# A change to a kernel

A Trainium2 kernel in raw Bass for eight cores. Each change is traced through the code before it is run; then its result is given, and at the end why.

## The inputs

From the reference program:

~~~python
D_MODEL = 1024
BATCH = 8
SEQ = 4096
DEPTH = 1
N_META = 16
SWA_HEADS = 8
SWA_KV_HEADS = 2
SWA_HEAD_DIM = 64
SWA_WIDTH = SWA_HEADS * SWA_HEAD_DIM
SWA_KV_WIDTH = SWA_KV_HEADS * SWA_HEAD_DIM
WINDOW = 128
GLA_HEADS = 4
GLA_WIDTH = D_MODEL - SWA_WIDTH
GLA_V_DIM = GLA_WIDTH // GLA_HEADS
GLA_K_DIM = GLA_V_DIM // 2
GLA_K_WIDTH = GLA_HEADS * GLA_K_DIM
GLA_GATE_RANK = 16
GLA_TAU = 16.0
GLA_CHUNK = 64
D_FF = ((8 * D_MODEL + 3 * 256 - 1) // (3 * 256)) * 256
LN_EPS = 1e-5
RMS_EPS = 1e-6
ALPHA = (2.0 * DEPTH) ** 0.25
BETA = (8.0 * DEPTH) ** -0.25
IN_SPLITS = (SWA_WIDTH, SWA_KV_WIDTH, SWA_KV_WIDTH,
             GLA_K_WIDTH, GLA_K_WIDTH, GLA_WIDTH,
             GLA_WIDTH, GLA_GATE_RANK)
D_IN = int(sum(IN_SPLITS))
NEG_INF = -1e30
def setup_inputs(seed: int = 0) -> dict:
    key = jax.random.key(seed)
    ks = jax.random.split(key, 20)
    f32 = jnp.float32
    nrm = lambda k, shape, s: jax.random.normal(k, shape, dtype=f32) * s
    col_scale = np.ones((D_IN,), dtype=np.float32)
    off = np.concatenate([[0], np.cumsum(IN_SPLITS)])
    col_scale[off[2]:off[3]] = BETA
    col_scale[off[5]:off[6]] = BETA
    return {
        "x": nrm(ks[0], (BATCH, SEQ, D_MODEL), 1.0),
        "meta_tokens": nrm(ks[1], (N_META, D_MODEL), 1.0),
        "ln_in_g": 1.0 + nrm(ks[2], (D_MODEL,), 0.02),
        "ln_in_b": nrm(ks[3], (D_MODEL,), 0.02),
        "w_in": nrm(ks[4], (DEPTH, D_MODEL, D_IN), D_MODEL ** -0.5) * jnp.asarray(col_scale),
        "b_in": nrm(ks[5], (DEPTH, D_IN), 0.02),
        "w_gate_lr2": nrm(ks[6], (DEPTH, GLA_GATE_RANK, GLA_K_WIDTH), GLA_GATE_RANK ** -0.5),
        "b_gate_lr2": nrm(ks[7], (DEPTH, GLA_K_WIDTH), 0.1),
        "attn_sinks": nrm(ks[8], (DEPTH, SWA_HEADS), 0.5),
        "gla_norm_g": 1.0 + nrm(ks[9], (DEPTH, GLA_V_DIM), 0.02),
        "w_out": nrm(ks[10], (DEPTH, D_MODEL, D_MODEL), BETA * D_MODEL ** -0.5),
        "ln1_g": 1.0 + nrm(ks[11], (DEPTH, D_MODEL), 0.02),
        "ln1_b": nrm(ks[12], (DEPTH, D_MODEL), 0.02),
        "w_ffn_gate": nrm(ks[13], (DEPTH, D_MODEL, D_FF), D_MODEL ** -0.5),
        "w_ffn_up": nrm(ks[14], (DEPTH, D_MODEL, D_FF), D_MODEL ** -0.5),
        "w_ffn_down": nrm(ks[15], (DEPTH, D_FF, D_MODEL), BETA * D_FF ** -0.5),
        "ln2_g": 1.0 + nrm(ks[16], (DEPTH, D_MODEL), 0.02),
        "ln2_b": nrm(ks[17], (DEPTH, D_MODEL), 0.02),
    }
~~~

## The kernel

This version passes the check below. Parts that the changes do not touch are left out, as marked.

~~~python
import numpy as np
from contextlib import ExitStack
import ml_dtypes
import concourse.bass as bass
import concourse.mybir as mybir
from concourse.bass_utils import run_bass_kernel_spmd
F32 = mybir.dt.float32
BF16 = mybir.dt.bfloat16
AF = mybir.ActivationFunctionType
ALU = mybir.AluOpType
D = 1024
NM = 16
DFF = 2816
NFC = DFF // 128
ALPHA = 2.0 ** 0.25
LN_EPS = 1e-5
RMS_EPS = 1e-6
TB = 512
LN8 = float(np.log(0.125))
NS = 5
NWI, NWD = 9, 11
C_TRI, C_Q, C_K, C_QG, C_KG, C_GLR, C_GN, C_SINK, C_NH, C_EPS = 0, 128, 136, 138, 140, 142, 143, 144, 152, 156
NC32 = 160
B_ID, B_CUR, B_PREV, B_ONE, B_ONEM = 0, 128, 256, 384, 448
NC16 = 512
V_GLA, V_SWA, V_R = 0, 512, 640
def host_consts():
# ... lines 28 to 42 left out
    for h in range(8):
        qrows[0, h, :] = slopes[h]
        qrows[1, h, :] = -slopes[h] * np.tile(a, TB // 128)
# ... lines 46 to 48 left out
    kb[0, :, :] = np.tile(a, 5)[None, :]
# ... lines 50 to 57 left out
    return c
def front_steps(b):
    s = [(("k", b, 0), 3.5), (("vs", b, 0), 2.0), (("gl", b, 0), 1.8)]
    s += [(("q", b, h), 1.8) for h in range(4)]
    s += [(("lg", b, 0), 1.0), (("lg", b, 1), 1.0), (("sp", b, 0), 0.0)]
    s += [(("q", b, 4), 1.8), (("q", b, 5), 1.8)]
    s += [(("cu", b, 0), 1.0), (("cu", b, 1), 1.0)]
    s += [(("q", b, 6), 1.8), (("q", b, 7), 1.8)]
    s += [(("qg", b, 0), 1.8), (("qg", b, 1), 1.8), (("kg", b, 0), 1.8), (("kg", b, 1), 1.8)]
    s += [(("vg", b, 0), 3.6), (("vg", b, 1), 3.6), (("rg", b, 0), 3.6), (("rg", b, 1), 3.6)]
    return s
def tile_steps(b, j):
    half = ("half", 0, 0)
    s = [("sc", b, 2 * j), half, ("kt", b, j), ("am", b, j), half]
    s += [("ot", b, j - 1)] if j > 0 else []
    s += [half, ("pv", b, 2 * j), half]
    s += [("op", b, j - 1), ("n1", b, j - 1)] if j > 0 else []
    s += [("sc", b, 2 * j + 1), half]
    s += [("m1", b, j - 1)] if j > 0 else []
    s += [("o", b, j), half, half, ("pv", b, 2 * j + 1), ("og", b, j), half]
    return s
def end_steps(b, nblk, dn):
    nxt = b + 1 < nblk
    d = [[dn[n]] if dn else [] for n in range(22)]
    n0 = lambda kind, j: [(kind, b + 1, j)] if nxt else []
    s = [("c1", b, 0), ("c1", b, 1)] + d[0] + [("ot", b, 3)] + d[1] + d[2] + [("op", b, 3), ("n1", b, 3)]
    s += d[3] + [("t1", b, 0)] + d[4] + [("m1", b, 3), ("c1", b, 2)] + d[5] + [("t1", b, 1)] + n0("ln", 0) + d[6] + d[7]
    s += [("c1", b, 3), ("t1", b, 2)] + n0("m0", 0) + d[8] + d[9] + n0("c0", 0) + [("t1", b, 3)] + d[10] + n0("ln", 1)
    s += d[11] + n0("t0", 0) + d[12] + n0("m0", 1) + d[13] + n0("c0", 1) + n0("ln", 2) + d[14] + n0("t0", 1)
    s += d[15] + n0("m0", 2) + n0("ln", 3) + d[16] + n0("c0", 2) + d[17] + n0("m0", 3) + d[18] + n0("t0", 2)
    s += d[19] + n0("c0", 3) + d[20] + d[21] + n0("t0", 3)
    return s
def first_order(nblk):
    casts = [("cf", 0, i) for i in range(NFC + NWD)]
    order = [("set", 0, 0), ("ml", 0, 0), ("lo", 0, 0), ("ln", 0, 0), ("m0", 0, 0), ("ln", 0, 1), ("m0", 0, 1), ("c0", 0, 0),
             ("t0", 0, 0), ("ln", 0, 2), ("m0", 0, 2), ("c0", 0, 1), ("t0", 0, 1), ("ln", 0, 3), ("m0", 0, 3), ("c0", 0, 2),
             ("t0", 0, 2), ("c0", 0, 3), ("t0", 0, 3)]
    steps = [step for step, _ in front_steps(0)]
    steps += [("xl", 1, j) for j in range(4)] if nblk > 1 else []
    for j in range(4):
        steps += [step for step in tile_steps(0, j) if step[0] != "half"]
    steps += end_steps(0, nblk, None)
    for n, step in enumerate(steps):
        order.append(step)
        if n >= 20 and n % 5 == 0:
            order += casts[:1]
            casts = casts[1:]
    return order, casts
def spread(order, casts):
    out, n, need = [], 0, {("gu", i): ("cf", 0, i) for i in range(NFC)}
    need.update({("wd", i): ("cf", 0, NFC + i) for i in range(NWD)})
    for step in order:
        kind, b, i = step
        if kind in ("gg", "gp", "dn"):
            c = need[CHUNK[kind](i)]
            while c in casts:
                out.append(casts.pop(0))
        out.append(step)
        n += 1 if n or kind == "gg" else 0
        if casts and n and n % 2 == 0:
            out.append(casts.pop(0))
    return out
def step_order(nblk):
    order, casts = first_order(nblk)
    for b in range(nblk):
        if b == 1:
            order = spread(order, casts)
        halves = [(kind, b, f) for f in range(NFC) for kind in ("gg", "gp")]
        dn = [("dn", b, i) for i in range(22)]
        norms = [(kind, b - 1, j) for j in range(4) for kind in ("n2", "m2")] if b > 0 else []
        if b + 1 == nblk:
            for n, step in enumerate(halves + dn):
                order += [step] + (norms[:1] if n % 3 == 2 else [])
                norms = norms[1:] if n % 3 == 2 else norms
            continue
        order += [halves.pop(0), halves.pop(0)]
        front = front_steps(b + 1)
        total, at, early = sum(w for _, w in front), 0.0, 10
        for n, (step, w) in enumerate(front):
            order.append(step)
            at += w
            order += norms[:1]
            norms = norms[1:]
            while early > max(0.0, 10 - 10 * at / total):
                order.append(halves.pop(0))
                early -= 1
        order += [("xl", b + 2, j) for j in range(4)] if b + 2 < nblk else []
        for j in range(4):
            for step in tile_steps(b + 1, j):
                order.append(halves.pop(0) if step[0] == "half" else step)
        order += halves + end_steps(b + 1, nblk, dn)
    order += [(kind, nblk - 1, j) for j in range(4) for kind in ("n2", "m2")]
    return order if nblk > 1 else spread(order, casts)
CHUNK = {"k": lambda i: ("wi", 0), "vs": lambda i: ("wi", 0), "q": lambda i: ("wi", 1 + i // 4), "qg": lambda i: ("wi", 3),
         "kg": lambda i: ("wi", 4), "vg": lambda i: ("wi", 5 + i), "rg": lambda i: ("wi", 7 + i), "gg": lambda i: ("gu", i),
         "gp": lambda i: ("gu", i),
         "dn": lambda i: ("wd", i // 2)}
NBANK = {"lo": 1, "k": 2, "vs": 1, "gl": 1, "lg": 1, "cu": 1, "q": 1, "qg": 1, "kg": 1, "vg": 2, "rg": 2, "kt": 1, "am": 1,
         "o": 2, "ot": 1, "op": 2, "t0": 1, "t1": 1, "sc": 3, "pv": 1}
NBANK_META = {"k": 1, "vs": 1, "gl": 1, "lg": 1, "cu": 1, "kg": 2, "vg": 1, "rg": 1}
def weight_plan(order):
    number, chunks, last = {}, [], []
    for step in order:
        kind, b, i = step
        if kind in CHUNK:
# ... lines 163 to 170 left out
    return number, chunks, last
def bank_plan(order):
    banks, n = {}, 0
    for step in order:
        kind, b, i = step
        k = NBANK.get(kind, 0)
        if kind in NBANK_META and b == 0 and (kind not in ("lg", "cu", "kg") or i == 1) and (kind != "rg" or i == 0):
            k += NBANK_META[kind]
        banks[step] = [(n + m) % 4 for m in range(k)]
        n += k
    return banks
def numbered(order, kinds):
    return {step: n for n, step in enumerate(s for s in order if s[0] in kinds)}
class Waits:
    def __init__(self, engine):
        self.engine, self.met = engine, {}
    def wait_ge(self, s, v):
        if v > self.met.get(s.name, 0):
            self.engine.wait_ge(s, v)
            self.met[s.name] = v
def build(nblk):
    S = nblk * TB
    nc = bass.Bass("TRN2", target_bir_lowering=False, dynamic_dma_scratch_size=4096)
    di = lambda n, s, d=F32: nc.dram_tensor(n, s, d, kind="ExternalInput").ap()
# ... lines 195 to 197 left out
    w_in = di("w_in", [NWI, 128, 2048])
    w_glr = di("w_glr", [128, 128])
# ... lines 200 to 209 left out
    out = nc.dram_tensor("out", [S, D], F32, kind="ExternalOutput").ap()
    wi_s = nc.dram_tensor("wi_s", [NWI, 128, 2048], BF16).ap()
    gu_s = nc.dram_tensor("gu_s", [NFC, 128, 2048], BF16).ap()
    wd_s = nc.dram_tensor("wd_s", [NWD, 128, 2048], BF16).ap()
    order = step_order(nblk)
# ... lines 215 to 218 left out
    for step, n in numbered(order, ("t0", "t1")).items():
        assert htn[("c" + step[0][1],) + step[1:]] == n
    wslot = lambda step: wnum[(step[1],) + CHUNK[step[0]](step[2])]
    tok = lambda b, j: 4 * (b % 3) + j
    with ExitStack() as es:
        sb = lambda n, s, d: es.enter_context(nc.sbuf_tensor(n, s, d))
        WS = [sb(f"WS{i}", [128, 2048], BF16) for i in range(NS)]
        W_OUT = sb("W_OUT", [128, 8, D], BF16)
        WGL = sb("WGL", [128, 8, 16], BF16)
        LNC = sb("LNC", [128, 6, D], F32)
        BTOK = sb("BTOK", [128, 1152], F32)
# ... lines 230 to 232 left out
        TOK = [sb(f"TOK{i}", [128, D], F32) for i in range(12)]
        HB = [sb(f"HB{i}", [128, D], BF16) for i in range(2)]
        HT0 = sb("HT0", [128, 8, TB], BF16)
        HMT = sb("HMT", [128, 8, 16], BF16)
        HT1 = sb("HT1", [128, 8, TB], BF16)
        QST = sb("QST", [67, 8, TB], BF16)
        KST = sb("KST", [67, 2, 640], BF16)
        VS = sb("VS", [128, 5, 128], BF16)
        KMT = sb("KMT", [67, 2, 32, 16], BF16)
        VM = sb("VM", [33, 2, 64], BF16)
        PT = sb("PT", [128, 2, TB], BF16)
        PTM = sb("PTM", [33, 2, TB], BF16)
        RDEN = sb("RDEN", [128, 256], F32)
        AT = sb("AT", [128, NFC, TB], BF16)
        SGF = sb("SGF", [128, TB], F32)
        GLR = sb("GLR", [32, TB], F32)
        GLRM = sb("GLRM", [32, 16], F32)
        GE = sb("GE", [128, 4, 256], F32)
        G32 = sb("G32", [128, 4, TB], F32)
        EBL = sb("EBL", [128, 2, 2, 4], F32)
        QTZ = sb("QTZ", [128, 4, TB], BF16)
        KTT = sb("KTT", [128, 2, TB], BF16)
        VG = sb("VG", [128, 4, TB], BF16)
        KH = sb("KH", [128, 2, 128], BF16)
        AM = sb("AM", [128, 4, 128], BF16)
        U = sb("U", [128, 2, 128], F32)
        SBF = sb("SBF", [128, 2, 128], BF16)
        OGB = sb("OGB", [128, TB], BF16)
        OST = sb("OST", [128, 4, TB], BF16)
        OGT = sb("OGT", [128, 4, TB], BF16)
        SQJ = sb("SQJ", [128, TB], BF16)
        SS = sb("SS", [128, 2, 4], F32)
        LNS = [sb(f"LNS{i}", [128, 16], F32) for i in range(4)]
        PB = [es.enter_context(nc.psum_tensor(f"PB{i}", [128, 512], F32)) for i in range(8)]
        PH = [p[:].bitcast(BF16) for p in PB]
        EB1 = G32[:, 0:2, :]
        EB2 = G32[:, 2:4, :]
        TH = [GE[:, 2 * i:2 * i + 2, :] for i in range(2)]
        WX = [AT[:, 4 * i:4 * i + 4, :].rearrange("p a b -> p (a b)") for i in range(4)]
        WOF = TOK[8:12]
        HM = HT1[:].rearrange("p a b -> p (a b)").bitcast(F32)
        XM = HM[0:16, 0:1024]
        GEM = HM[0:16, 1024:1280]
        EB2M = HM[:, 1280:1312].rearrange("p (k t) -> p k t", k=2)
        KTM = HM[:, 1312:1328].bitcast(BF16).rearrange("p (k t) -> p k t", k=2)
        KHM = HM[0:16, 1328:1456].bitcast(BF16)
        VGM = HM[0:16, 1456:1712].bitcast(BF16)
        IDB = C16[:, B_ID:B_ID + 128]
        TRI = C32[:, C_TRI:C_TRI + 128]
        MCUR = C16[:, B_CUR:B_CUR + 128]
        MPREV = C16[:, B_PREV:B_PREV + 128]
        bias = lambda c, rows=slice(0, 128): C32[rows, c:c + 1]
        sem = lambda n: es.enter_context(nc.semaphore(n))
        m_ln0, m_lnc, m_c16, m_c32, m_wg2, m_aug, m_btok, m_wgl, m_wout, m_wof = (
            sem(n) for n in ("m_ln0", "m_lnc", "m_c16", "m_c32", "m_wg2", "m_aug", "m_btok", "m_wgl", "m_wout", "m_wof"))
        m_x = [sem(f"m_x{i}") for i in range(12)]
        m_out = [sem(f"m_out{i}") for i in range(12)]
        m_ws = [sem(f"m_ws{i}") for i in range(NS)]
        m_cast = [sem(f"m_cast{i}") for i in range(6)]
        m_wc = [sem(f"m_wc{i}") for i in range(NWI)]
        m_wb = [sem(f"m_wb{i}") for i in range(NWI)]
        m_meta = sem("m_meta")
        (p_meta, p_ht, p_k, p_vs, p_gl, p_lg, p_cu, p_q, p_qg, p_kg, p_vg, p_rg, p_kt, p_a, p_o, p_u, p_ot, p_op,
         p_sc, p_pv, p_gu, p_dn) = (sem(n) for n in (
            "p_meta", "p_ht", "p_k", "p_vs", "p_gl", "p_lg", "p_cu", "p_q", "p_qg", "p_kg", "p_vg", "p_rg", "p_kt", "p_a",
            "p_o", "p_u", "p_ot", "p_op", "p_sc", "p_pv", "p_gu", "p_dn"))
        (a_set, a_meta, a_hb, a_ht, a_kp, a_k, a_glr, a_ge, a_sp, a_cu, a_q, a_tg, a_kh, a_sq, a_ot, a_pt, a_ptm, a_sg) = (
            sem(n) for n in ("a_set", "a_meta", "a_hb", "a_ht", "a_kp", "a_k", "a_glr", "a_ge", "a_sp", "a_cu", "a_q", "a_tg", "a_kh",
                             "a_sq", "a_ot", "a_pt", "a_ptm", "a_sg"))
        (d_set, d_meta, d_ls, d_lv, d_lt, d_lo, d_vp, d_vs, d_qg, d_kg, d_vg, d_r, d_rg, d_am, d_u, d_sbf, d_og, d_rd, d_ost,
         d_h1, d_sg, d_at, d_hr) = (sem(n) for n in (
            "d_set", "d_meta", "d_ls", "d_lv", "d_lt", "d_lo", "d_vp", "d_vs", "d_qg", "d_kg", "d_vg", "d_r", "d_rg", "d_am", "d_u",
            "d_sbf", "d_og", "d_rd", "d_ost", "d_h1", "d_sg", "d_at", "d_hr"))
        g_set, g_rs, g_se, g_ss, g_pt = (sem(n) for n in ("g_set", "g_rs", "g_se", "g_ss", "g_pt"))
        NDSET = 5
        ncast = lambda name, i: {"gu": 0, "wd": NFC}[name] + i
        block = es.enter_context(nc.Block())
        @block.sync
        def _(sp):
            on = Waits(sp)
            def load_weights(n):
                b, name, i = wchunks[n]
                if n >= NS:
                    kind, lb, li = wlast[n - NS]
                    if n < 2 * NS:
                        on.wait_ge(m_wb[n - NS], 16)
                    if kind in ("vs", "kg") and lb == 0:
                        on.wait_ge(p_meta, {"vs": 3, "kg": 8}[kind])
                    elif kind == "vs":
                        on.wait_ge(p_vs, lb + 1)
# ... lines 323 to 344 left out
            for step in order:
# ... lines 346 to 359 left out
                elif kind == "xl":
# ... lines 361 to 365 left out
                    t = 4 * b + i
                    sp.dma_start(out=TOK[s][:], in_=x[t * 128:(t + 1) * 128, :]).then_inc(m_x[s], 16)
                elif kind in CHUNK and b == 0 and CHUNK[kind](i) == ("wi", kept):
                    c = kept
                    on.wait_ge(m_wc[c], 16)
                    sp.dma_start(out=wi_s[c], in_=WS[c][:] if c < NS else WX[c - NS]).then_inc(m_wb[c], 16)
                    kept += 1
                    if kept == 8:
# ... lines 374 to 380 left out
            for s in range(12):
                on.wait_ge(m_out[s], 16 * ((nblk - 1 - s // 4) // 3 + 1))
        @block.gpsimd
        def _(pool):
            on = Waits(pool)
            def cast(c, o, a):
                if c >= 6:
                    on.wait_ge(m_cast[c % 6], 16 * (c // 6))
                pool.dma_start(out=o, in_=a).then_inc(m_cast[c % 6], 16)
            for step in order:
                kind, b, i = step
                T = 4 * b + i
                if kind == "set":
                    on.wait_ge(m_x[1], 16)
                    for c in range(NS):
                        pool.dma_start(out=WS[c][:], in_=w_in[c]).then_inc(m_wc[c], 16)
                        if c == 0:
                            pool.dma_start(out=WGL[:].rearrange("p k n -> p (k n)"), in_=w_glr).then_inc(m_wgl, 16)
                    for c in range(NS, NWI):
                        pool.dma_start(out=WX[c - NS], in_=w_in[c]).then_inc(m_wc[c], 16)
                    pool.dma_start(out=W_OUT[:, 0:4, :].rearrange("p k n -> p (k n)"), in_=w_out[0]).then_inc(m_wout, 16)
                elif kind == "cf":
                    if i < NFC:
                        cast(i, gu_s[i], w_gu[i])
                    else:
                        cast(i, wd_s[i - NFC], w_fd[i - NFC])
                elif kind in ("ml", "ln", "n1", "n2"):
                    n = lnn[step]
                    L = LNS[n % 4][0:16] if kind == "ml" else LNS[n % 4]
                    on.wait_ge(m_c32, 16)
                    on.wait_ge(d_lv, n + 1)
                    pool.tensor_tensor(out=L[:, 14:15], in0=L[:, 14:15], in1=C32[0:L.shape[0], C_NH:C_NH + 1],
                                       op=ALU.pow).then_inc(g_rs, 1)
                elif kind == "m2":
                    s = tok(b, i)
                    on.wait_ge(d_lo, lnn[("n2", b, i)] + 1)
                    pool.dma_start(out=out[T * 128:(T + 1) * 128, :], in_=TOK[s][:]).then_inc(m_out[s], 16)
                elif kind == "sc":
                    n = 8 * b + i
                    n0 = 2 * n - min(n, 2)
                    nt = 1 if n < 2 else 2
                    for t, m in ((0, MCUR), (1, MPREV))[:nt]:
                        on.wait_ge(m_c16, 16)
                        on.wait_ge(a_pt, n0 + t + 1)
                        v = PT[:, t, :].rearrange("p (g q) -> p g q", g=4)
                        pool.tensor_tensor(out=v, in0=v, in1=m.unsqueeze(1).broadcast_to([128, 4, 128]),
                                           op=ALU.mult).then_inc(g_pt, 1)
                elif kind == "og":
                    on.wait_ge(a_sq, T + 1)
                    pool.tensor_tensor(out=SS[:, T % 2, :], in0=SS[:, T % 2, :], in1=C32[:, C_EPS:C_EPS + 4],
                                       op=ALU.add).then_inc(g_se, 1)
                    on.wait_ge(g_se, T + 1)
                    pool.tensor_tensor(out=SS[:, T % 2, :], in0=SS[:, T % 2, :], in1=C32[:, C_NH:C_NH + 4],
                                       op=ALU.pow).then_inc(g_ss, 1)
        @block.tensor
        def _(pe):
            on = Waits(pe)
            freed = {}
            def bank(k, s, v):
                if k in freed:
                    on.wait_ge(*freed[k])
                freed[k] = (s, v)
                return PB[k]
            def weights(step):
                kind, b, i = step
                if (b,) + CHUNK[kind](i) not in wnum:
                    c = CHUNK[kind](i)[1]
                    on.wait_ge(m_wc[c], 16)
                    return WX[c - NS]
                n = wslot(step)
                if n < NS:
                    on.wait_ge(m_wc[n], 16)
                    return WS[n]
                on.wait_ge(m_ws[n % NS], 16 * (n // NS))
                return WS[n % NS]
            def mm_group(o, pairs):
                n = len(pairs)
                for idx, (l, r) in enumerate(pairs):
                    ins = pe.matmul(o, lhsT=l, rhs=r, start=(idx == 0), stop=(idx == n - 1))
                return ins
            for step in order:
                kind, b, i = step
                T = 4 * b + i
# ... lines 464 to 475 left out
                elif kind in ("t0", "t1"):
# ... lines 477 to 480 left out
                    for kk in range(8):
                        ins = pe.transpose(out=PH[bk[0]][:, kk * 128:(kk + 1) * 128], in_=HB[n % 2][:, kk * 128:(kk + 1) * 128],
                                           identity=IDB)
                    ins.then_inc(p_ht, 1)
                elif kind == "k":
                    W = weights(step)
# ... lines 487 to 490 left out
                    if b == 0:
                        on.wait_ge(a_meta, 2)
                        o = bank(bk[2], a_meta, 4)
                        for k in range(2):
                            ins = mm_group(o[0:64, k * 16:(k + 1) * 16],
                                           [(W[:, kk * 256 + 64 * k:kk * 256 + 64 * k + 64], HMT[:, kk, :]) for kk in range(8)])
                        ins.then_inc(p_meta, 1)
                elif kind == "vs":
                    W = weights(step)
# ... lines 500 to 504 left out
                    if b == 0:
                        o = bank(bk[1], d_meta, 1)
                        mm_group(o[0:16, 0:128], [(HMT[:, kk, :], W[:, kk * 256 + 128:kk * 256 + 256])
                                                  for kk in range(8)]).then_inc(p_meta, 1)
                elif kind == "gl":
                    on.wait_ge(m_wgl, 16)
                    o = bank(bk[0], a_glr, b + 1)
                    mm_group(o[0:16, :], [(WGL[:, kk, :], HT0[:, kk, :]) for kk in range(8)]).then_inc(p_gl, 1)
                    if b == 0:
                        o = bank(bk[1], a_meta, 5)
                        mm_group(o[0:16, 0:16], [(WGL[:, kk, :], HMT[:, kk, :]) for kk in range(8)]).then_inc(p_meta, 1)
                elif kind == "lg":
                    on.wait_ge(m_wg2, 16)
                    on.wait_ge(a_glr, b + 1)
                    on.wait_ge(d_set, NDSET)
                    o = bank(bk[0], a_ge, 2 * b + i + 1)
                    for m in range(2):
                        ins = pe.matmul(o[:, m * 256:(m + 1) * 256], lhsT=GLR[:, (2 * i + m) * 128:(2 * i + m + 1) * 128],
                                        rhs=WG2[:, :], start=True, stop=True)
                    ins.then_inc(p_lg, 1)
                    if b == 0 and i == 1:
                        on.wait_ge(a_meta, 5)
                        o = bank(bk[1], a_meta, 6)
                        pe.matmul(o[0:16, 0:256], lhsT=GLRM[:, :], rhs=WG2[:, :], start=True, stop=True).then_inc(p_meta, 1)
                elif kind == "cu":
                    on.wait_ge(m_c32, 16)
# ... lines 531 to 536 left out
                    if b == 0 and i == 1:
                        on.wait_ge(a_meta, 7)
                        o = bank(bk[1], a_meta, 9)
                        for p in range(2):
                            ins = pe.matmul(o[:, p * 16:(p + 1) * 16], lhsT=GEM[:, p * 128:(p + 1) * 128], rhs=TRI[0:16, 0:16],
                                            start=True, stop=True)
                        ins.then_inc(p_meta, 1)
                elif kind == "q":
                    W = weights(step)
# ... lines 546 to 548 left out
                elif kind in ("qg", "kg"):
                    W = weights(step)
                    o = bank(bk[0], d_qg if kind == "qg" else d_kg, 2 * b + i + 1)
                    mm_group(o[:, :], [(W[:, kk * 256 + 128 * i:kk * 256 + 128 * i + 128], HT0[:, kk, :])
                                       for kk in range(8)]).then_inc(p_qg if kind == "qg" else p_kg, 1)
                    if kind == "kg" and b == 0 and i == 1:
                        o = bank(bk[1], d_meta, 2)
# ... lines 556 to 564 left out
                elif kind in ("vg", "rg"):
                    W = weights(step)
# ... lines 567 to 650 left out
                elif kind == "pv":
# ... lines 652 to 658 left out
                    onem = C16[0:33, B_ONEM:B_ONEM + 64]
                    on.wait_ge(g_pt, n0 + (2 if t > 0 else 1))
                    on.wait_ge(a_ptm, n + 1)
                    on.wait_ge(d_vs, b + 1)
                    on.wait_ge(d_meta, 1)
                    on.wait_ge(d_set, NDSET)
                    pb = bank(bk[0], d_ost, n + 1)
                    for hf in range(2):
# ... lines 667 to 671 left out
                    for hf in range(2):
# ... lines 673 to 676 left out
                        ins = pe.matmul(o, lhsT=onem, rhs=ptm[:, :, hf, :], start=False, stop=True)
                    ins.then_inc(p_pv, 1)
                elif kind == "gg":
                    n = b * NFC + i
                    W = weights(step)
                    on.wait_ge(a_ht, htn[("c1", b, 3)] + 1)
                    o = bank(4 + 2 * (i % 2), d_sg, n + 1)
                    mm_group(o[:, :], [(W[:, kk * 128:(kk + 1) * 128], HT1[:, kk, :]) for kk in range(8)]).then_inc(p_gu, 1)
                elif kind == "gp":
                    n = b * NFC + i
                    W = weights(step)
                    o = bank(5 + 2 * (i % 2), d_at, n + 1)
                    mm_group(o[:, :], [(W[:, 1024 + kk * 128:1024 + (kk + 1) * 128], HT1[:, kk, :]) for kk in range(8)]).then_inc(p_gu, 1)
                elif kind == "dn":
                    n, hf, s = b * 22 + i, i // 11, i % 11
                    W = weights(step)
                    on.wait_ge(d_at, b * NFC + 2 * s + 2)
                    for sub in range(2):
                        fc = 2 * s + sub
                        w0 = (i % 2) * 1024 + sub * 512
                        for j in range(4):
                            if fc == 0:
                                bank(4 + j, d_hr, 8 * b + 4 * hf + j + 1)
                            ins = pe.matmul(PB[4 + j][:, :], lhsT=AT[:, fc, j * 128:(j + 1) * 128], rhs=W[:, w0:w0 + 512],
                                            start=(fc == 0), stop=(fc == NFC - 1))
                    ins.then_inc(p_dn, 1)
        @block.scalar
        def _(act):
            on = Waits(act)
            for step in order:
                kind, b, i = step
                T = 4 * b + i
                bk = banks[step]
                if kind == "lo":
                    on.wait_ge(d_lo, lnn[("ml", 0, 0)] + 1)
                    act.activation(out=HB[1][0:16, :], in_=XM, func=AF.Copy).then_inc(a_meta, 1)
                    on.wait_ge(p_meta, 1)
                    act.activation(out=HMT[:], in_=PH[bk[0]][:, 0:128].rearrange("p (k t) -> p k t", k=8),
                                   func=AF.Copy).then_inc(a_meta, 1)
                    on.wait_ge(m_c32, 16)
                    act.mul(out=C32[0:64, C_Q:C_Q + 8], in_=C32[0:64, C_Q:C_Q + 8], mul=0.125).then_inc(a_set, 1)
                    act.activation(out=C32[32:33, C_SINK:C_SINK + 8], in_=C32[32:33, C_SINK:C_SINK + 8], func=AF.Exp).then_inc(a_set, 1)
                elif kind in ("c0", "c1"):
                    n = htn[step]
                    on.wait_ge(d_lo, lnn[("ln" if kind == "c0" else "n1", b, i)] + 1)
                    on.wait_ge(p_ht, n - 1)
                    on.wait_ge(p_meta, 1)
                    act.activation(out=HB[n % 2][:], in_=TOK[tok(b, i)][:], func=AF.Copy).then_inc(a_hb, 1)
                elif kind in ("t0", "t1"):
                    n = htn[("c" + kind[1], b, i)]
                    dst = HT0 if kind == "t0" else HT1
                    on.wait_ge(p_ht, n + 1)
                    act.activation(out=dst[:, :, i * 128:(i + 1) * 128], in_=PH[bk[0]].rearrange("p (k t) -> p k t", k=8),
                                   func=AF.Copy).then_inc(a_ht, 1)
                elif kind == "k":
# ... lines 732 to 740 left out
                    if b == 0:
                        on.wait_ge(p_meta, 2)
                        for k in range(2):
                            act.activation(out=KMT[0:64, k, :, :], in_=PB[bk[2]][0:64, k * 16:(k + 1) * 16].unsqueeze(1)
                                           .broadcast_to([64, 32, 16]), func=AF.Identity, bias=bias(C_K + k, slice(0, 64)),
                                           scale=1.0).then_inc(a_meta, 1)
                elif kind == "gl":
                    on.wait_ge(p_gl, b + 1)
                    on.wait_ge(a_glr, b)
                    on.wait_ge(d_set, NDSET)
                    act.activation(out=GLR[0:16, :], in_=PB[bk[0]][0:16, :], func=AF.Identity, bias=bias(C_GLR, slice(0, 16)),
                                   scale=1.0).then_inc(a_glr, 1)
                    if b == 0:
                        on.wait_ge(p_meta, 4)
                        act.activation(out=GLRM[0:16, :], in_=PB[bk[1]][0:16, 0:16], func=AF.Identity,
                                       bias=bias(C_GLR, slice(0, 16)), scale=1.0).then_inc(a_meta, 1)
                elif kind == "lg":
# ... lines 758 to 762 left out
                    if b == 0 and i == 1:
                        on.wait_ge(p_meta, 5)
                        act.activation(out=GEM, in_=PB[bk[1]][0:16, 0:256], func=AF.Exp, scale=-1.0).then_inc(a_meta, 1)
                elif kind == "sp":
# ... lines 767 to 771 left out
                elif kind == "cu":
# ... lines 773 to 781 left out
                    if b == 0 and i == 1:
                        on.wait_ge(p_meta, 6)
                        v = PB[bk[1]][:, 0:32].rearrange("p (k t) -> p k t", k=2)
                        act.activation(out=EB2M, in_=v, func=AF.Exp, scale=-1.0).then_inc(a_meta, 1)
# ... lines 786 to 843 left out
        def _(dve):
            on = Waits(dve)
            def norm_first(n, t, L, gain):
                P = t.shape[0]
                on.wait_ge(d_lo, n - 3)
                dve.bn_stats(out=L[:, 0:6], in_=t[:, 0:512])
                dve.bn_stats(out=L[:, 6:12], in_=t[:, 512:1024]).then_inc(d_ls, 1)
                on.wait_ge(d_ls, 2 * n + 1)
                dve.bn_aggr(out=L[:, 12:14], in_=L[:, 0:12]).then_inc(d_ls, 1)
                on.wait_ge(d_ls, 2 * n + 2)
                dve.tensor_scalar(out=L[:, 14:15], in0=L[:, 13:14], scalar1=LN_EPS, scalar2=None, op0=ALU.add).then_inc(d_lv, 1)
                dve.scalar_tensor_tensor(out=t, in0=t, scalar=L[:, 12:13], in1=LNC[0:P, gain, :], op0=ALU.subtract,
                                         op1=ALU.mult).then_inc(d_lt, 1)
            def norm_last(n, t, L, gain):
                P = t.shape[0]
                on.wait_ge(g_rs, n + 1)
                on.wait_ge(d_lt, n + 1)
                dve.scalar_tensor_tensor(out=t, in0=t, scalar=L[:, 14:15], in1=LNC[0:P, gain + 1, :], op0=ALU.mult,
                                         op1=ALU.add).then_inc(d_lo, 1)
            for step in order:
                kind, b, i = step
                T = 4 * b + i
                bk = banks[step]
                if kind == "set":
                    dve.memset(VM[:], 0.0).then_inc(d_set, 1)
                    dve.memset(GLR[:], 1.0).then_inc(d_set, 1)
                    dve.memset(GLRM[:], 1.0).then_inc(d_set, 1)
                    dve.memset(PTM[:], 0.0).then_inc(d_set, 1)
                    dve.memset(QTZ[:], 0.0)
                elif kind == "ml":
                    on.wait_ge(m_meta, 16)
                    on.wait_ge(m_ln0, 32)
                    norm_first(lnn[step], XM, LNS[lnn[step] % 4][0:16], 0)
                elif kind == "lo":
                    n = lnn[("ml", 0, 0)]
                    norm_last(n, XM, LNS[n % 4][0:16], 0)
                    on.wait_ge(d_set, 4)
                    on.wait_ge(a_set, 2)
                    on.wait_ge(m_c16, 16)
                    for h in range(8):
                        k, g = h // 4, h % 4
                        ins = dve.tensor_scalar(out=PTM[32:33, k, g * 128:(g + 1) * 128].rearrange("p (a c) -> p a c", a=2), in0=C16[32:33, B_ONE:B_ONE + 64].unsqueeze(1)
                                                .broadcast_to([1, 2, 64]), scalar1=C32[32:33, C_SINK + h:C_SINK + h + 1],
                                                scalar2=None, op0=ALU.mult)
                    ins.then_inc(d_set, 1)
                elif kind in ("ln", "n1", "n2"):
                    s = tok(b, i)
# ... lines 891 to 893 left out
                    else:
                        on.wait_ge(m_lnc, 64)
                        on.wait_ge(d_h1, 2 * T + 2)
                        if kind == "n2":
                            on.wait_ge(d_hr, 8 * b + 5 + i)
                    norm_first(lnn[step], TOK[s][:], LNS[lnn[step] % 4], {"ln": 0, "n1": 2, "n2": 4}[kind])
                elif kind in ("m0", "m1", "m2"):
                    n = lnn[({"m0": "ln", "m1": "n1", "m2": "n2"}[kind], b, i)]
                    norm_last(n, TOK[tok(b, i)][:], LNS[n % 4], {"m0": 0, "m1": 2, "m2": 4}[kind])
                elif kind == "vs":
# ... lines 904 to 909 left out
                    dve.tensor_tensor(out=VS[:, 1:5, :], in0=PB[bk[0]][:, :].rearrange("p (j c) -> p j c", j=4),
                                      in1=BTOK[:, V_SWA:V_SWA + 128].unsqueeze(1).broadcast_to([128, 4, 128]), op=ALU.add).then_inc(d_vs, 1)
                    if b == 0:
                        on.wait_ge(p_meta, 3)
                        on.wait_ge(d_set, 1)
                        dve.tensor_tensor(out=VM[0:16, :, :], in0=PB[bk[1]][0:16, 0:128].rearrange("p (k d) -> p k d", k=2),
                                          in1=BTOK[0:16, V_SWA:V_SWA + 128].rearrange("p (k d) -> p k d", k=2),
# ... lines 917 to 1003 left out
                elif kind == "pv":
                    n, j, k = 8 * b + i, i // 2, i % 2
                    pb = PB[bk[0]]
                    on.wait_ge(p_pv, n + 1)
                    on.wait_ge(d_ost, n)
                    dve.reciprocal(out=RDEN[:, 0:256], in_=pb[:, 256:512]).then_inc(d_rd, 1)
                    on.wait_ge(d_rd, n + 1)
                    on.wait_ge(p_op, 8 * b)
                    dve.tensor_tensor(out=OST[:, 2 * k:2 * k + 2, j * 128:(j + 1) * 128],
                                      in0=pb[:, 0:256].rearrange("p (a q) -> p a q", a=2),
                                      in1=RDEN[:, 0:256].rearrange("p (a q) -> p a q", a=2), op=ALU.mult).then_inc(d_ost, 1)
                elif kind == "op":
                    for hf in range(2):
                        cs = slice(hf * 512, (hf + 1) * 512)
                        on.wait_ge(p_op, 2 * T + hf + 1)
                        t = TOK[tok(b, i)]
                        dve.scalar_tensor_tensor(out=t[:, cs], in0=t[:, cs], scalar=ALPHA, in1=PB[bk[hf]][:, :],
                                                 op0=ALU.mult, op1=ALU.add).then_inc(d_h1, 1)
                elif kind == "gg":
                    n = b * NFC + i
                    on.wait_ge(a_sg, n + 1)
                    dve.scalar_tensor_tensor(out=SGF[:], in0=SGF[:], scalar=1.0, in1=PB[4 + 2 * (i % 2)][:, :], op0=ALU.add,
                                             op1=ALU.mult).then_inc(d_sg, 1)
                elif kind == "gp":
                    n = b * NFC + i
                    on.wait_ge(p_gu, 2 * n + 2)
                    on.wait_ge(d_sg, n + 1)
                    for c in range(NS, NWI):
                        on.wait_ge(m_wb[c], 16)
                    dve.scalar_tensor_tensor(out=AT[:, i, :], in0=SGF[:], scalar=0.5, in1=PB[5 + 2 * (i % 2)][:, :], op0=ALU.mult,
                                             op1=ALU.mult).then_inc(d_at, 1)
                elif kind == "dn" and i % 11 == 10:
                    hf = i // 11
                    cs = slice(hf * 512, (hf + 1) * 512)
                    on.wait_ge(p_dn, b * 22 + i + 1)
                    for j in range(4):
                        t = TOK[tok(b, j)]
                        on.wait_ge(d_lo, lnn[("n1", b, j)] + 1)
                        dve.scalar_tensor_tensor(out=t[:, cs], in0=t[:, cs], scalar=ALPHA, in1=PB[4 + j][:, :],
                                                 op0=ALU.mult, op1=ALU.add).then_inc(d_hr, 1)
    return nc
def lay_out(inputs, bi):
    f = lambda k: np.asarray(inputs[k], dtype=np.float32)
    c = np.ascontiguousarray
# ... lines 1048 to 1051 left out
    w_in, b_in = f("w_in")[0], f("b_in")[0]
# ... lines 1053 to 1079 left out
def kernel(**inputs):
    Bn, S, _ = np.asarray(inputs["x"]).shape
    nc = build(S // TB)
    in_maps = [lay_out(inputs, bi) for bi in range(Bn)]
    res = run_bass_kernel_spmd(nc, in_maps, core_ids=list(range(Bn)))
    return np.stack([np.asarray(r["out"], dtype=np.float32) for r in res.results], axis=0)
~~~

## The check

Each version is built for the chip and then run in the instruction-level simulator with its race detector on. The run must end, and the outputs must be finite and agree with the reference within bounds. A version can fail by a data race, a semaphore race, a deadlock, NaN or inf, wrong values, a read of memory that it has not written, or a refusal by the build. The simulator fills memory that was never written with NaN and refuses most reads of bytes that still belong to an earlier tile.

## Change 1, to the kernel above

~~~diff
--- before.py
+++ after.py
@@ -89,17 +89,21 @@
     return s
 def first_order(nblk):
     casts = [("cf", 0, i) for i in range(NFC + NWD)]
-    order = [("set", 0, 0), ("ml", 0, 0), ("lo", 0, 0), ("ln", 0, 0), ("m0", 0, 0), ("ln", 0, 1), ("m0", 0, 1), ("c0", 0, 0),
-             ("t0", 0, 0), ("ln", 0, 2), ("m0", 0, 2), ("c0", 0, 1), ("t0", 0, 1), ("ln", 0, 3), ("m0", 0, 3), ("c0", 0, 2),
-             ("t0", 0, 2), ("c0", 0, 3), ("t0", 0, 3)]
-    steps = [step for step, _ in front_steps(0)]
+    e = lambda *kinds: [(k[:2], 0, int(k[2:])) for k in kinds]
+    n0 = lambda kind, j: [(kind, 1, j)] if nblk > 1 else []
+    order = [("set", 0, 0)] + e("ln0", "ln1", "m00", "c00", "ln2", "m01", "t00", "c01", "ln3", "m02", "t01", "c02", "ml0", "m03",
+                                "t02", "lo0", "c03", "t03")
+    steps = [step for step, _ in front_steps(0)][:16]
     steps += [("xl", 1, j) for j in range(4)] if nblk > 1 else []
-    for j in range(4):
-        steps += [step for step in tile_steps(0, j) if step[0] != "half"]
-    steps += end_steps(0, nblk, None)
+    steps += e("sc0", "qg0", "qg1", "pv0", "sc1", "kg0", "kg1", "pv1", "sc2", "vg0", "pv2", "vg1", "sc3", "rg0", "pv3", "rg1")
+    steps += e("sc4", "kt0", "am0", "pv4") + n0("ln", 0) + [("sc", 0, 5), ("o", 0, 0)] + n0("m0", 0) + [("pv", 0, 5), ("og", 0, 0)]
+    steps += e("sc6", "kt1", "am1", "ot0", "pv6", "op0", "n10", "sc7") + [("o", 0, 1)] + e("m10", "pv7", "og1", "c10")
+    steps += e("kt2", "am2", "ot1", "op1", "n11", "t10") + [("o", 0, 2)] + e("m11", "og2", "c11")
+    steps += e("kt3", "am3", "ot2", "op2", "n12", "t11") + [("o", 0, 3)] + e("m12", "og3", "c12")
+    steps += e("ot3", "op3", "n13", "t12", "m13", "c13", "t13")
     for n, step in enumerate(steps):
         order.append(step)
-        if n >= 20 and n % 5 == 0:
+        if n >= 8 and n % (3 if n < 24 else 4) == 0:
             order += casts[:1]
             casts = casts[1:]
     return order, casts
@@ -129,16 +133,26 @@
             for n, step in enumerate(halves + dn):
                 order += [step] + (norms[:1] if n % 3 == 2 else [])
                 norms = norms[1:] if n % 3 == 2 else norms
+            for j in range(4):
+                order += [("dt", b, j)] + [(kind, b, j) for kind in ("n2", "m2")]
             continue
-        order += [halves.pop(0), halves.pop(0)]
+        early = 10
+        if b == 0:
+            for j in range(4):
+                order += [("ln", 1, j)] if j > 0 else []
+                order += [halves.pop(0), halves.pop(0)]
+                order += ([("m0", 1, j)] if j > 0 else []) + [("c0", 1, j), halves.pop(0), ("t0", 1, j)]
+            early = 0
+        else:
+            order += [halves.pop(0), halves.pop(0)]
         front = front_steps(b + 1)
-        total, at, early = sum(w for _, w in front), 0.0, 10
+        total, at, most = sum(w for _, w in front), 0.0, early
         for n, (step, w) in enumerate(front):
             order.append(step)
             at += w
             order += norms[:1]
             norms = norms[1:]
-            while early > max(0.0, 10 - 10 * at / total):
+            while early > max(0.0, most - most * at / total):
                 order.append(halves.pop(0))
                 early -= 1
         order += [("xl", b + 2, j) for j in range(4)] if b + 2 < nblk else []
@@ -146,7 +160,6 @@
             for step in tile_steps(b + 1, j):
                 order.append(halves.pop(0) if step[0] == "half" else step)
         order += halves + end_steps(b + 1, nblk, dn)
-    order += [(kind, nblk - 1, j) for j in range(4) for kind in ("n2", "m2")]
     return order if nblk > 1 else spread(order, casts)
 CHUNK = {"k": lambda i: ("wi", 0), "vs": lambda i: ("wi", 0), "q": lambda i: ("wi", 1 + i // 4), "qg": lambda i: ("wi", 3),
          "kg": lambda i: ("wi", 4), "vg": lambda i: ("wi", 5 + i), "rg": lambda i: ("wi", 7 + i), "gg": lambda i: ("gu", i),
@@ -293,9 +306,9 @@
         m_wb = [sem(f"m_wb{i}") for i in range(NWI)]
         m_meta = sem("m_meta")
         (p_meta, p_ht, p_k, p_vs, p_gl, p_lg, p_cu, p_q, p_qg, p_kg, p_vg, p_rg, p_kt, p_a, p_o, p_u, p_ot, p_op,
-         p_sc, p_pv, p_gu, p_dn) = (sem(n) for n in (
+         p_sc, p_pv, p_gu, p_dn, p_dt) = (sem(n) for n in (
             "p_meta", "p_ht", "p_k", "p_vs", "p_gl", "p_lg", "p_cu", "p_q", "p_qg", "p_kg", "p_vg", "p_rg", "p_kt", "p_a",
-            "p_o", "p_u", "p_ot", "p_op", "p_sc", "p_pv", "p_gu", "p_dn"))
+            "p_o", "p_u", "p_ot", "p_op", "p_sc", "p_pv", "p_gu", "p_dn", "p_dt"))
         (a_set, a_meta, a_hb, a_ht, a_kp, a_k, a_glr, a_ge, a_sp, a_cu, a_q, a_tg, a_kh, a_sq, a_ot, a_pt, a_ptm, a_sg) = (
             sem(n) for n in ("a_set", "a_meta", "a_hb", "a_ht", "a_kp", "a_k", "a_glr", "a_ge", "a_sp", "a_cu", "a_q", "a_tg", "a_kh",
                              "a_sq", "a_ot", "a_pt", "a_ptm", "a_sg"))
@@ -387,17 +400,16 @@
                 if c >= 6:
                     on.wait_ge(m_cast[c % 6], 16 * (c // 6))
                 pool.dma_start(out=o, in_=a).then_inc(m_cast[c % 6], 16)
+            def cast_in(c):
+                pool.dma_start(out=WS[c][:] if c < NS else WX[c - NS], in_=w_in[c]).then_inc(m_wc[c], 16)
             for step in order:
                 kind, b, i = step
                 T = 4 * b + i
                 if kind == "set":
                     on.wait_ge(m_x[1], 16)
-                    for c in range(NS):
-                        pool.dma_start(out=WS[c][:], in_=w_in[c]).then_inc(m_wc[c], 16)
-                        if c == 0:
-                            pool.dma_start(out=WGL[:].rearrange("p k n -> p (k n)"), in_=w_glr).then_inc(m_wgl, 16)
-                    for c in range(NS, NWI):
-                        pool.dma_start(out=WX[c - NS], in_=w_in[c]).then_inc(m_wc[c], 16)
+                    cast_in(0)
+                    pool.dma_start(out=WGL[:].rearrange("p k n -> p (k n)"), in_=w_glr).then_inc(m_wgl, 16)
+                elif kind == "qg" and b == 0 and i == 0:
                     pool.dma_start(out=W_OUT[:, 0:4, :].rearrange("p k n -> p (k n)"), in_=w_out[0]).then_inc(m_wout, 16)
                 elif kind == "cf":
                     if i < NFC:
@@ -411,6 +423,9 @@
                     on.wait_ge(d_lv, n + 1)
                     pool.tensor_tensor(out=L[:, 14:15], in0=L[:, 14:15], in1=C32[0:L.shape[0], C_NH:C_NH + 1],
                                        op=ALU.pow).then_inc(g_rs, 1)
+                    if kind == "ln" and b == 0:
+                        cast_in(2 * i + 1)
+                        cast_in(2 * i + 2)
                 elif kind == "m2":
                     s = tok(b, i)
                     on.wait_ge(d_lo, lnn[("n2", b, i)] + 1)
@@ -516,7 +531,7 @@
                 elif kind == "lg":
                     on.wait_ge(m_wg2, 16)
                     on.wait_ge(a_glr, b + 1)
-                    on.wait_ge(d_set, NDSET)
+                    on.wait_ge(d_set, 3)
                     o = bank(bk[0], a_ge, 2 * b + i + 1)
                     for m in range(2):
                         ins = pe.matmul(o[:, m * 256:(m + 1) * 256], lhsT=GLR[:, (2 * i + m) * 128:(2 * i + m + 1) * 128],
@@ -689,17 +704,28 @@
                     mm_group(o[:, :], [(W[:, 1024 + kk * 128:1024 + (kk + 1) * 128], HT1[:, kk, :]) for kk in range(8)]).then_inc(p_gu, 1)
                 elif kind == "dn":
                     n, hf, s = b * 22 + i, i // 11, i % 11
+                    if b + 1 == nblk and i >= 12:
+                        continue
                     W = weights(step)
+                    own = 0 if b + 1 == nblk and hf == 1 else 4
                     on.wait_ge(d_at, b * NFC + 2 * s + 2)
                     for sub in range(2):
                         fc = 2 * s + sub
                         w0 = (i % 2) * 1024 + sub * 512
                         for j in range(4):
                             if fc == 0:
-                                bank(4 + j, d_hr, 8 * b + 4 * hf + j + 1)
-                            ins = pe.matmul(PB[4 + j][:, :], lhsT=AT[:, fc, j * 128:(j + 1) * 128], rhs=W[:, w0:w0 + 512],
+                                bank(own + j, d_hr, 8 * b + 4 * hf + j + 1)
+                            ins = pe.matmul(PB[own + j][:, :], lhsT=AT[:, fc, j * 128:(j + 1) * 128], rhs=W[:, w0:w0 + 512],
                                             start=(fc == 0), stop=(fc == NFC - 1))
                     ins.then_inc(p_dn, 1)
+                elif kind == "dt":
+                    for m in range(12, 22):
+                        W = weights(("dn", b, m))
+                        for sub in range(2):
+                            fc = 2 * (m - 11) + sub
+                            w0 = (m % 2) * 1024 + sub * 512
+                            ins = pe.matmul(PB[i][:, :], lhsT=AT[:, fc, tc], rhs=W[:, w0:w0 + 512], start=False, stop=(fc == NFC - 1))
+                    ins.then_inc(p_dt, 1)
         @block.scalar
         def _(act):
             on = Waits(act)
@@ -709,6 +735,7 @@
                 bk = banks[step]
                 if kind == "lo":
                     on.wait_ge(d_lo, lnn[("ml", 0, 0)] + 1)
+                    on.wait_ge(p_ht, 2)
                     act.activation(out=HB[1][0:16, :], in_=XM, func=AF.Copy).then_inc(a_meta, 1)
                     on.wait_ge(p_meta, 1)
                     act.activation(out=HMT[:], in_=PH[bk[0]][:, 0:128].rearrange("p (k t) -> p k t", k=8),
@@ -720,7 +747,8 @@
                     n = htn[step]
                     on.wait_ge(d_lo, lnn[("ln" if kind == "c0" else "n1", b, i)] + 1)
                     on.wait_ge(p_ht, n - 1)
-                    on.wait_ge(p_meta, 1)
+                    if n >= 3:
+                        on.wait_ge(p_meta, 1)
                     act.activation(out=HB[n % 2][:], in_=TOK[tok(b, i)][:], func=AF.Copy).then_inc(a_hb, 1)
                 elif kind in ("t0", "t1"):
                     n = htn[("c" + kind[1], b, i)]
@@ -747,7 +775,7 @@
                 elif kind == "gl":
                     on.wait_ge(p_gl, b + 1)
                     on.wait_ge(a_glr, b)
-                    on.wait_ge(d_set, NDSET)
+                    on.wait_ge(d_set, 3)
                     act.activation(out=GLR[0:16, :], in_=PB[bk[0]][0:16, :], func=AF.Identity, bias=bias(C_GLR, slice(0, 16)),
                                    scale=1.0).then_inc(a_glr, 1)
                     if b == 0:
@@ -877,6 +905,7 @@
                 elif kind == "lo":
                     n = lnn[("ml", 0, 0)]
                     norm_last(n, XM, LNS[n % 4][0:16], 0)
+                elif kind == "gl" and b == 0:
                     on.wait_ge(d_set, 4)
                     on.wait_ge(a_set, 2)
                     on.wait_ge(m_c16, 16)
@@ -1032,7 +1061,12 @@
                         on.wait_ge(m_wb[c], 16)
                     dve.scalar_tensor_tensor(out=AT[:, i, :], in0=SGF[:], scalar=0.5, in1=PB[5 + 2 * (i % 2)][:, :], op0=ALU.mult,
                                              op1=ALU.mult).then_inc(d_at, 1)
-                elif kind == "dn" and i % 11 == 10:
+                elif kind == "dt":
+                    on.wait_ge(p_dt, i + 1)
+                    t = TOK[tok(b, i)]
+                    dve.scalar_tensor_tensor(out=t[:, 512:1024], in0=t[:, 512:1024], scalar=ALPHA, in1=PB[i][:, :],
+                                             op0=ALU.mult, op1=ALU.add).then_inc(d_hr, 1)
+                elif kind == "dn" and i % 11 == 10 and not (b + 1 == nblk and i == 21):
                     hf = i // 11
                     cs = slice(hf * 512, (hf + 1) * 512)
                     on.wait_ge(p_dn, b * 22 + i + 1)
~~~

### Trace

1. The hunks, in order.
 - `first_order`: new opening (ln/c0/t0 before ml/lo), hand-merged block 0, denser casts, block 1's ln0/m00 included.
 - `step_order`: block 1's remaining c0/t0 placed among 12 FFN halves, `most`, new `dt` steps, final norms moved.
 - New semaphore `p_dt`.
 - Pool: `cast_in` spread over the `ln` steps, W_OUT load moved to `qg`.
 - PE: `lg` waits d_set 3; `dn` skips i>=12 in the last block and uses banks 0-3 for its second half; new `dt`.
 - ACT: `lo` waits p_ht 2, `c0` drops p_meta for n<3, `gl` waits d_set 3.
 - DVE: sink rows of PTM move to `gl`; `dt` evacuates; the last `dn` evacuation is skipped.

2. Norm counters. The opening sequence of first halves is ln0, ln1, ln2, ln3, ml, so lnn is 0..4. The last halves run m00, m01, m02, m03, lo, the same order, so d_lo reaches 1..5. ml uses LNS[4%4]=LNS[0] and `on.wait_ge(d_lo, n - 3)` asks 1, given by m00. Pool raises g_rs in the same ln/ml order. Afterwards ln(1,0)/m0(1,0), n10/m10, up to n13/m13, then ln(1,1)/m0(1,1) are strict pairs. No count is off.

3. HB slots. c00 uses HB0, c01 HB1, c02 HB0, lo HB1, c03 HB1. Can lo overwrite c01's data before t01 reads it? The added `on.wait_ge(p_ht, 2)` means t00 and t01 finished. c03 has n=3, so `if n >= 3` keeps the p_meta wait and lo's transpose has read HB1. For c02, `p_ht >= 1` covers HB0. Later, c12 (n=6) wants p_ht 5, and t10 precedes it; c13 (n=7) wants 6, and t11 precedes it; c0(1,0) (n=8) wants 7, given by t12. The t order equals the c order, so the assertion on `htn` holds.

4. Engine cycles in the opening: ACT runs c00, t00, c01, t01, c02, t02, lo, c03, t03. lo waits d_lo 5; DVE reaches it through ml, m03, lo, whose inputs are DMA loads and pool results. PE runs t00, t01, t02, lo, t03. Every wait points back in the common order, so no loop forms.

5. Do the earlier ln and t0 steps lose a wait that ml or lo used to give them, m_ln0 for LNC or m_c16 for IDB? The entry lines of `ln` on DVE and of `t0` on PE are left out, so no finding rests there. Pool's `ln` has its own m_c32 wait.

6. d_set. The increments are VM 1, GLR 2, GLRM 3, PTM 4, sink 5. lg reads GLR/GLRM and gl writes them, so 3 is enough. Does ACT still see the PTM memset finished before writing PTM in `sc`? ACT has waited d_lo 5 in `lo`, which DVE raises after its memsets in its FIFO stream. The sink write covers only `PTM[32:33]`; PE reads it in pv behind `d_set, NDSET`. On DVE at gl, a_set 2 comes from ACT's `lo`, an earlier step. Closed by those waits.

7. Pool loads. set issues chunk 0; ln i issues 2i+1 and 2i+2: (1,2), (3,4), (5,6), (7,8). All nine are issued once with 16 on their own m_wc. Uses come as k 0, q0 1, q4 2, qg 3, kg 4, vg 5 and 6, rg 7 and 8, so `kept` advances in the same order. W_OUT goes out at qg0, long before op0.

8. Block 0 merge. `front_steps(0)[:16]` ends at q7; qg0, qg1, kg0, kg1, vg0, vg1, rg0, rg1 appear once each. sc and pv alternate 0..7, so PT and PTM are written once per reader. o0 comes after rg1, kt0, am0; ot0 sits between og0 and o1, ot1 before og2, so OGB is read before its rewrite. op0 follows pv1. The meta order lo, k, vs, gl, lg1, sp, cu1, kg1, vg0, vg1, rg0 is kept, so p_meta and a_meta values stand. HT1 overlays the meta buffers; t10 depends on c10, m10, op0, o0, hence on the meta state already consumed.

9. Banks: `bank_plan` recomputes from the new order, and `bank()` waits on the consumer of the earlier use. sc0 takes three banks and qg0 the fourth; qg1 waits for the consumer of sc0's first bank, which needs only sc0. That closes.

10. FFN halves for b=0: 3 per j gives 12, front gives none since early is 0, tiles give 8 each, 32; total 44 = 2*22. Order j=0: gg0, gp0, c0, gg1, t0; j=1: ln, gp1, gg2, m0, c0, gp2, t0. gg waits `htn[("c1",0,3)]+1` = 8, supplied by t13 before. By this time roughly 23 casts have been placed, covering all 22 gu chunks; `spread` inserts any other before its use.

11. Tail, b=7. dn 0..10 accumulate in banks 4-7 and dn 10 waits for all 22 AT rows. dn 11 (fc 0,1) opens banks 0-3, each through `bank(own + j, ...)`, with start at fc 0 and no stop. dt i then covers m 12..21, fc 2..21, into bank i, start=False, stop at 21. The Trainium skill says a matmul without first_mm adds where the bit is set; each bank holds only this group, so the sum is whole.

12. Are the weights still resident for four passes? m 12..21 uses chunks 6..10, five chunks, and NS=5. Loading them displaces 1..5, last read by dn 3, 5, 7, 9, 11, all still executed with p_dn increments (dn 11 gives 22b+12). No later load exists, so the skipped p_dn values are asked by nobody printed; load_weights is partly left out. `tc` in dt is presumably set per step in the omitted PE lines; no printed line decides it.

13. DVE tail: dn 10 adds 4 to d_hr (8b+4), dt i makes it 8b+5+i, exactly what n2 asks. dt reads bank i after p_dt i+1 while PE writes bank i+1, so there is no bank collision. TOK columns 512:1024 follow the n1 norms, which dn 10's waits on d_lo covered. m2 follows n2 in the same loop, so outputs are stored once.

14. Weighing: slots, counters and bank groups all agree. The riskiest new access is dt's repeated read of five weight slots, closed by exactly five final chunks with no load after them. Remaining doubt lies in unseen lines: the entry waits of ln and t0, and `tc`. The forecast is a pass.

Verdict before the run: it passes the check (chance of passing: 78 in 100).

### Result

The version passed the check. It also gave the right result on a Trainium2 chip.

## Why change 1 passed

A near version deadlocked:

~~~text
DeadlockException: Deadlock detected!
simulate(): machine quiescent with 5 timeline(s) still parked — deadlock:
  Core 0: PE waits for ACT, ACT waits for PE.
  Core 0: PE is stuck at I-1793 (EventSemaphore, just before kernel.py:658): a_q (Sem197) is 7 and must be >= 8. ACT I-12721 (Activation, kernel.py:822) would add 1, but comes 172 instructions after I-12549, where ACT is stuck; 55 more instructions would add to it.
  Core 0: ACT is stuck at I-12549 (EventSemaphore, just before kernel.py:859): p_sc (Sem182) is 0 and must be >= 1. PE I-1795 (Matmult, kernel.py:658) would add 1, but comes 2 instructions after I-1793, where PE is stuck; 189 more instructions would add to it.
[cut]
~~~

From that version to this one:

~~~diff
--- before.py
+++ after.py
@@ -94,5 +94,5 @@
     order = [("set", 0, 0)] + e("ln0", "ln1", "m00", "c00", "ln2", "m01", "t00", "c01", "ln3", "m02", "t01", "c02", "ml0", "m03",
                                 "t02", "lo0", "c03", "t03")
-    steps = [step for step, _ in front_steps(0)][:15]
+    steps = [step for step, _ in front_steps(0)][:16]
     steps += [("xl", 1, j) for j in range(4)] if nblk > 1 else []
     steps += e("sc0", "qg0", "qg1", "pv0", "sc1", "kg0", "kg1", "pv1", "sc2", "vg0", "pv2", "vg1", "sc3", "rg0", "pv3", "rg1")
~~~

The easiest place to break was the hand-merged block 0. `front_steps(0)` is now cut by `[:16]`, and the rest is typed out with `e(...)`. By count, entries 1 to 14 are k, vs, gl, q0 to q3, lg0, lg1, sp, q4, q5, cu0 and cu1. Entry 15 is q6 and entry 16 is q7. The typed continuation opens with `"sc0"` and names no q step, so the slice bound alone keeps q7.

The near version's `[:15]` drops q7 and nothing restores it. ACT then raises a_q only seven times before sc0. The message shows `a_q (Sem197) is 7 and must be >= 8` on PE just before the matmul that adds to p_sc, while ACT waits for p_sc >= 1. The next a_q increment stands 172 instructions later in ACT's stream, behind that wait, so the two engines hold each other.

The message's remaining increments agree: 1 + 55 = 56, which is the eight q steps of each of the seven later blocks. With `[:16]` the eighth increment precedes sc0.

The wait itself is in a left-out part, so its text comes from the message. The deciding rule comes from code and message together: an increment must precede, on its engine, any wait that only its consumer's later work can release.

The trace in hindsight. The forecast was right. Step 8 decided it by noting that the slice "ends at q7" and that the remaining steps appear once. It did not tie q7 to the eighth a_q count, so the deadlock just one entry away went unnamed.

Step 10 is false: "roughly 23 casts have been placed, covering all 22 gu chunks". The 86 steps place 5 casts below n = 24 and 16 from there on, 21 in all, covering 21 gu chunks; `spread` supplies the last before its use.

Step 5 and `tc` in step 12 were left open because the lines that decide them are left out, and step 6 leaned on unprinted ACT `sc` lines. The simulator pass settles those doubts for the simulator, and the separate chip run gave the right result.

To carry over. When a generated step list is cut by a slice and continued by hand, count the slice entry by entry and check that every step whose semaphore count the next step waits for is still in the list.
